# A change to a kernel

A Trainium2 kernel in raw Bass. Each change is traced through the code before it is run; then its result is given, and at the end why.

## The inputs

From the reference program:

~~~python
D_MODEL = 1024
BATCH = 1
SEQ = 256
DEPTH = 2
GRID_W = 64
CTX_LEN = 256
N_MOD = 9
D_FF = 2816
RMS_EPS = 1e-6
NEG_INF = -1e30
ROPE_THETA = 10000.0
N_MIX_GROUPS = 4
GROUP_W = D_MODEL // N_MIX_GROUPS
MIX_W = N_MIX_GROUPS * GROUP_W
MLA_HEADS = 4
MLA_NOPE = 64
MLA_ROPE = 32
MLA_V = GROUP_W // MLA_HEADS
MLA_Q_LORA = 256
MLA_KV_LORA = 128
MLA_QBLK = 128
NAT_HEADS = 4
NAT_HD = GROUP_W // NAT_HEADS
NAT_KR = 8
NAT_KC = 16
GDN_HEADS = 4
GDN_DK = 64
GDN_DV = GROUP_W // GDN_HEADS
GDN_CHUNK = 64
SSM_HEADS = 4
SSM_P = GROUP_W // SSM_HEADS
SSM_GROUPS = 2
SSM_STATE = 128
SSM_CHUNK = 128
CONV_K = 5
MLA_COLS = MLA_Q_LORA + MLA_KV_LORA + MLA_ROPE
NAT_COLS = 3 * GROUP_W
GDN_QK = GDN_HEADS * GDN_DK
GDN_QKV = 2 * GDN_QK + GDN_HEADS * GDN_DV
GDN_COLS = GDN_QKV + GROUP_W + 4 * GDN_HEADS
SSM_XBC = GROUP_W + 2 * SSM_GROUPS * SSM_STATE
SSM_COLS = GROUP_W + SSM_XBC + 2 * SSM_HEADS
IN_COLS = MLA_COLS + NAT_COLS + GDN_COLS + SSM_COLS
~~~

The reference program's inputs, by name, type and shape:

~~~text
x: float32 [1, 256, 1024]
c: float32 [1, 1024]
ctx: float32 [1, 256, 1024]
c_ctx: float32 [1024]
w_mod: float32 [2, 1024, 9216]
b_mod: float32 [2, 9216]
norm_g: float32 [2, 6, 1024]
ffn1_w1: float32 [2, 1024, 2816]
ffn1_w3: float32 [2, 1024, 2816]
ffn1_w2: float32 [2, 2816, 1024]
ffn2_w1: float32 [2, 1024, 2816]
ffn2_w3: float32 [2, 1024, 2816]
ffn2_w2: float32 [2, 2816, 1024]
w_in: float32 [2, 1024, 3256]
w_out: float32 [2, 1024, 1024]
mla_gq: float32 [2, 256]
mla_gkv: float32 [2, 128]
mla_wuq: float32 [2, 256, 384]
mla_wukv: float32 [2, 128, 512]
mla_gout: float32 [2, 256]
nat_rpb: float32 [2, 4, 15, 31]
nat_gout: float32 [2, 256]
gdn_conv_w: float32 [2, 5, 768]
gdn_a_log: float32 [2, 2, 4]
gdn_dt_bias: float32 [2, 2, 4]
gdn_gnorm: float32 [2, 64]
ssm_conv_w: float32 [2, 5, 768]
ssm_conv_b: float32 [2, 768]
ssm_a_log: float32 [2, 2, 4]
ssm_dt_bias: float32 [2, 2, 4]
ssm_d: float32 [2, 4]
ssm_gnorm: float32 [2, 256]
~~~

## The kernel

This version passes the check below. Parts that the changes do not touch are left out, as marked.

~~~python
from contextlib import ExitStack
import numpy as np
import concourse.bass as bass
from concourse import mybir
F32 = mybir.dt.float32
F32R = mybir.dt.float32r
ALU = mybir.AluOpType
ACT = mybir.ActivationFunctionType
AX = mybir.AxisListType.X
P = 128
RING = 4
# ... lines 12 to 22 stand in the diff
    c[:, C_IDENT:C_IDENT + P] = j == i
    c[:, C_ONES:C_ONES + P] = 1.0
    for d, keep in enumerate((j <= i, j >= i)):
        c[:, C_TRI + d * P:C_TRI + (d + 1) * P] = keep
        c[:, C_NEG + d * P:C_NEG + (d + 1) * P] = np.where(keep, 0.0, NEG)
    c[:, C_PAIR:C_PAIR + P] = (j // 64) == (i // 64)
    c[:, C_FLIP:C_FLIP + P] = (j // grid_w == i // grid_w) & (j % grid_w == grid_w - 1 - i % grid_w)
    q, k = grid_w - 1 - np.arange(P)[:, None] % grid_w, np.arange(grid_w)[None, :]
    first = np.clip(q - window // 2, 0, grid_w - window)
    c[:, C_NATM:C_NATM + grid_w] = np.where((k >= first) & (k < first + window), 0.0, NEG)
    quarter = rope // 4
    freqs = theta ** (-np.arange(quarter, dtype=np.float32) / quarter)
    pos = np.arange(lat)
    for h, p in enumerate((pos // grid_w, pos % grid_w)):
        ang = (p[None, :].astype(np.float32) * freqs[:, None]).astype(np.float32)
        for r in range(2):
            at = 64 + h * 2 * quarter + r * quarter
            c[at:at + quarter, C_COS:C_COS + lat] = np.cos(ang)
            c[at:at + quarter, C_SIN:C_SIN + lat] = np.sin(ang)
        for n in range(quarter):
# ... lines 43 to 55 stand in the diff
          ffn2_w1, ffn2_w3, ffn2_w2, w_in, w_out, mla_gq, mla_gkv, mla_wuq, mla_wukv, mla_gout, nat_rpb,
          nat_gout, gdn_conv_w, gdn_a_log, gdn_dt_bias, gdn_gnorm, ssm_conv_w, ssm_conv_b, ssm_a_log,
          ssm_dt_bias, ssm_d, ssm_gnorm):
    LAYERS, D, _ = w_in.shape
    KC = D // P
    FF = ffn1_w1.shape[2]
    FB = FF // P
    LAT, CTX = x.shape[1], ctx.shape[1]
    T = LAT + CTX
# ... lines 65 to 67 left out
    NH = 4
    ROWS, RW = 4, 64
    NT = T // P
    MLA_SCALE, NAT_SCALE, GDN_SCALE = 96 ** -0.5, 64 ** -0.5, 64 ** -0.5
    PARTS = 2
    HB = FB // PARTS
# ... lines 74 to 77 left out
    IN_WIDTH = [sum(w for _, w in ranges) for ranges in IN_PIECES]
# ... lines 79 to 99 left out
    for place, count in MOD_PLAN.items():
# ... lines 101 to 103 left out
    with es:
# ... lines 105 to 109 left out
        uT = sb("uT", [P, KC, T])
        cst = sb("cst", [P, C_END])
# ... lines 112 to 126 left out
        ps = [es.enter_context(nc.psum_tensor(f"bank{b}", [P, 512], F32)) for b in range(8)]
        sems = {}
        def sem(name):
            if name not in sems:
                sems[name] = es.enter_context(nc.semaphore(name))
            return sems[name]
        ident = cst[:, C_IDENT:C_IDENT + P]
# ... lines 134 to 139 left out
        def view(at, *shape, parts=slice(0, P)):
            n = int(np.prod(shape))
            v = arena[parts, at:at + n]
            if len(shape) == 1:
                return v
            names = "abcd"[:len(shape)]
            return v.rearrange(f"p ({' '.join(names)}) -> p {' '.join(names)}",
                               **{k: s for k, s in zip(names, shape)})
# ... lines 148 to 166 left out
        CIN = 4
# ... lines 168 to 177 left out
        natb = view(ATT + 9216, 2, NH, 256)
        att_sq = view(ATT, 2, NT, 256)
        k_tm = view(8288, NT, 256)
        v_tm = view(9312, NT, 256)
        x_tm = view(10336, NT, 256)
        b_tm = view(11360, NT, 256)
# ... lines 184 to 193 stand in the diff
        sdec = dec
        S_g = view(21600, 4, P)
        r_g = view(22112, 2, 256)
        vn_g = view(22624, 2, 256)
        kd_g = view(23136, 2, 256)
        tmp_g = view(23648, 2, 256)
        S_s = view(24160, 2, 256)
        tmp_s = view(24672, 2, 256)
        sc_s = uT[:, 4:6, :]
        xdt = uT[:, 6, :].rearrange("p (d n) -> p d n", d=2)
        xdc = uT[:, 7, :].rearrange("p (d n) -> p d n", d=2)
# ... lines 205 to 208 left out
        uTf = uT[:, :, :].rearrange("p k t -> p (k t)")
# ... lines 210 to 235 left out
            def link(ins):
                count[0] += 1
                ins.then_inc(s, 1)
                eng.wait_ge(s, count[0])
# ... lines 240 to 245 left out
        row_copied, row_turned, mod_copied = sem("row_copied"), sem("row_turned"), sem("mod_copied")
# ... lines 247 to 272 left out
        IN_LAST_UNIT = [max(n for n, unit in enumerate(UNITS) if unit[1] == j) for j in range(len(IN_PIECES))]
        CIN_UNIT = {d[1]: n for n, (_, _, _, _, d) in enumerate(UNITS) if d[0] == "cin"}
        B_TILE = (1, 0, 3, 2)
        def tile_of(d, n):
            return n if d == 0 else B_TILE[n]
        def att_units(l):
# ... lines 279 to 285 stand in the diff
            return KC * (4 * l + {0: 0, 1: 1, "out": 2, 2: 3}[j])
        def y_before(l, j):
            return (2 * PARTS + 1) * KC * l + (0, PARTS * KC, (PARTS + 1) * KC)[j]
        def halves(l, after):
            return (0, 1) if l < LAYERS - 1 or not after else (1,)
        def pre_halves(l, j):
# ... lines 292 to 296 left out
        def tiles_of(hs):
            return [2 * h + i for h in hs for i in range(2)]
# ... lines 299 to 305 left out
        def mix_pieces(l):
            counts = list(MIX_PIECES[l])
            counts[7:9] = [counts[7]] * NT + [counts[8]] * NT
            bounds = [MOD_FIRST["mix", l]]
            for count in counts:
                bounds.append(bounds[-1] + count)
            assert bounds[-1] == bounds[0] + MOD_PLAN["mix", l]
            pieces = list(zip(bounds, bounds[1:]))
            return {"in": pieces[0], "mla": pieces[1:3], "attention": pieces[3], "prep": pieces[4:7],
                    "invert": pieces[7:7 + NT], "scan": pieces[7 + NT:-1], "end": pieces[-1]}
        block = es.enter_context(nc.Block())
        @block.sync
        def _(sp):
            def piece(n, turn, srcs):
# ... lines 320 to 325 left out
                for dst, src in srcs:
                    sp.dma_start(dst, src).then_inc(weights_landed[n % RING], 16)
# ... lines 328 to 339 left out
            def mod_pieces(place, first=0, last=None):
                if place not in MOD_PLAN:
                    return
                for g in range(MOD_FIRST[place] + first, MOD_FIRST[place] + (last or MOD_PLAN[place])):
                    l, p = divmod(g, MOD_PIECES)
                    n = MOD_PIECE[g]
                    src = rows(w_mod[l])[:, :, p * 256:(p + 1) * 256]
                    piece(n, 0, [(cols(n, KC, 256)[:, h:h + 4, :], src[:, h:h + 4, :]) for h in (0, 4)])
            def up_srcs(w1, w3, part):
                def srcs(p, n):
                    dst = ring[:, n % RING, 0:2048].rearrange("p (w k n) -> p w k n", w=2, k=KC)
# ... lines 351 to 353 left out
            def down_srcs(w2, part):
                def srcs(p, n):
                    dst = cols(n, HB, P)
# ... lines 357 to 363 left out
            sp.dma_start(cst[:, :], consts[:, :]).then_inc(head_in, 16)
# ... lines 365 to 367 left out
            for t in range(NT):
                src = (ctx if t < 2 else x)[0, (t % 2) * P:(t % 2 + 1) * P, :]
                sp.dma_start(xin[:, t, :], src).then_inc(params_in, 16)
            dmas = NT
            for l in range(LAYERS):
# ... lines 373 to 385 left out
                for at, gp, sp_ in ((0, gdn_dt_bias, ssm_dt_bias), (16, gdn_a_log, ssm_a_log)):
                    for kind, par in enumerate((gp, sp_)):
                        dst = gpar[:, l, at:at + 16].rearrange("p (d k h) -> p d k h", d=2, k=2)[:, :, kind, :]
                        rows_of.append((dst, par[l].partition_broadcast(P)))
                rows_of.append((gpar[:, l, 32:36], ssm_d[l].partition_broadcast(P)))
                for dst, src in rows_of:
                    sp.dma_start(dst, src).then_inc(params_in, 16)
# ... lines 393 to 395 left out
            for l in range(LAYERS):
# ... lines 397 to 399 left out
                for j, ranges in enumerate(IN_PIECES):
                    n = FIRST_PIECE["in", l] + j
                    dst = cols(n, KC, IN_WIDTH[j])
# ... lines 403 to 414 left out
                with nc.allow_non_contiguous_dma(reason="Toeplitz expansion of the window bias"):
                    for t in range(2):
                        for rq in range(2):
                            for h in range(NH):
                                at = ((l * NH + h) * 15 + 7 - (2 * t + rq)) * 31 + 15 - (RW - 1)
                                src = bass.AP(nat_rpb.tensor, at, [(1, RW), (31, ROWS), (1, RW)])
                                dst = natb[rq * RW:(rq + 1) * RW, t, h, :].rearrange("p (r k) -> p r k", r=ROWS)
                                sp.dma_start(dst, src).then_inc(nat_bias_in, 16)
                mod_pieces(("mix", l), first=RING)
                for j in range(OUT_PIECES):
                    n = FIRST_PIECE["out", l] + j
                    dst = cols(n, KC, 256)
# ... lines 427 to 434 left out
        def _(pe):
# ... lines 436 to 438 left out
            def setup():
                pe.wait_ge(params_in, 16 * PARAM_DMAS)
                pe.wait_ge(mod_copied, START_EARLY)
# ... lines 442 to 453 left out
            def mod_work(first, last, banks=(6,)):
# ... lines 455 to 461 left out
                for g in range(first, last):
                    n = MOD_PIECE[g]
                    landed(n)
                    if g >= first + len(banks) or (g == first and g):
                        pe.wait_ge(mod_copied, g if g == first else g - len(banks) + 1)
                    for k in range(KC):
                        product = pe.matmul(ps[banks[(g - first) % len(banks)]][0:2, 256:512], scT[:, k, :],
                                            ring[:, n % RING, k * 256:(k + 1) * 256],
                                            start=k == 0, stop=k == KC - 1)
                    product.then_inc(pieces_done, 1)
# ... lines 472 to 490 left out
            def gap(l, j):
# ... lines 492 to 499 left out
                if m[0]:
                    mod_work(*m[2])
                    pe.wait_ge(mod_copied, m[2][0])
# ... lines 503 to 564 left out
            def mla_prep(l):
# ... lines 566 to 569 left out
                mods = mix_pieces(l)["mla"]
# ... lines 571 to 579 left out
                pe.wait_ge(mod_copied, mods[0][1])
# ... lines 581 to 655 left out
            def scan_prep(l):
# ... lines 657 to 673 left out
                for n, b in enumerate((4, 5, 6, 7, 8, 9, 2, 3)):
# ... lines 675 to 678 left out
                    for t in range(NT):
                        last = pe.transpose(ps[4 + n % 2][:, t * P:(t + 1) * P],
                                            convT[:, b, t * P:(t + 1) * P], ident)
                    last.then_inc(sem("tm_turned"), 1)
            def decays(bank, t, d, kind):
                last = pe.matmul(bank[:, :].rearrange("p (h n) -> p h n", h=NH), ident,
                                 negmask(d).unsqueeze(1).to_broadcast([P, NH, P]), start=True, stop=False,
                                 skip_group_check=True)
                for h in range(NH):
                    c0 = d * 8 + kind * 4 + h
                    last = pe.matmul(bank[:, h * P:(h + 1) * P],
                                     gates[:, 5, t, c0:c0 + 1].to_broadcast([P, P]), tri(d),
# ... lines 691 to 734 stand in the diff
                                                 start=True, stop=True)
                            last.then_inc(sem("tu_ready"), 1)
            def scan(l):
                for n in range(NT):
                    k = l * NT + n
                    ts = [tile_of(d, n) for d in range(2)]
# ... lines 741 to 751 left out
                    for d in range(2):
                        tk = slice(ts[d] * P, (ts[d] + 1) * P)
# ... lines 754 to 757 left out
                    for d in range(2):
                        decays(ps[6 + d], ts[d], d, 1).then_inc(sem("sgr_ready"), 1)
                    mods = mix_pieces(l)["scan"][n]
# ... lines 761 to 786 left out
                    pe.wait_ge(mod_copied, mods[1])
                    for d in range(2):
                        for h in range(NH):
                            hs = slice(h * 64, (h + 1) * 64)
# ... lines 791 to 833 left out
            pe.transpose(ps[1][:, 0:16], crow[0:16, :], ident[0:16, 0:16]).then_inc(cond_turned, 1)
# ... lines 835 to 840 left out
            pe.wait_ge(mod_copied, MOD_PLAN["start", 0])
# ... lines 842 to 862 left out
        def _(act):
            meet = meeting(act)
            link = linked(act, sem("act_link"))
            A = nc.scalar.activation
            def setup():
# ... lines 868 to 872 left out
                for m in range(KC):
                    act.wait_ge(setup_t, 2 + m)
                    A(xT[:, m, :], ps[(2 + m) % 8][:, :], ACT.Copy).then_inc(setup_copied, 1)
                for l in range(LAYERS):
                    link(A(gpar[:, l, 16:32], gpar[:, l, 16:32], ACT.Exp))
            def mod_work(first, last, banks=(6,)):
# ... lines 879 to 884 left out
                def copy_turned(g):
                    l, p = divmod(g, MOD_PIECES)
                    act.wait_ge(row_turned, g + 1)
                    A(modT[:, l, 2 * p:2 * p + 2, :],
                      ps[banks[(g - first) % len(banks)]][:, 256:260].rearrange("p (b v) -> p b v", b=2),
                      ACT.Copy).then_inc(mod_copied, 1)
# ... lines 891 to 896 left out
            def round_piece(n, turn, floats, high=wh):
                act.wait_ge(weights_landed[n % RING], 32 * (n // RING + 1) + 32 * turn)
                act.wait_ge(pieces_done, n - 1 + RING * turn)
                A(high[:, n % 2, 0:floats], ring[:, n % RING, 0:floats], ACT.Copy).then_inc(wh_ready, 1)
            def norm(n, t0):
                act.wait_ge(sums_ready, n + 1)
                A(rms[:, t0:T], ps[5][:, t0:T], ACT.Sqrt, bias=epsc[:, 0:1], scale=1.0 / D).then_inc(rms_ready, 1)
            def round_in_place(l, m):
                act.wait_ge(ul_ready, split_before(l, 1) + m + 1)
                A(uTh[:, m, :], uT[:, m, :], ACT.Copy).then_inc(uTh_ready, 1)
            def prenorm(l, j, piece=None):
                hs = pre_halves(l, j)
                t0 = HALF * hs[0]
                p = 3 * l + j
                for m in range(KC):
                    if p:
                        act.wait_ge(x_ready, 8 * (p - 1) + m + 1)
                    A(sq[:, m, t0:T], xT[:, m, t0:T], ACT.Square).then_inc(x_squared, 1)
# ... lines 915 to 920 left out
                for m in range(KC):
# ... lines 922 to 928 left out
                    A(uh[:, m, t0:T], uT[:, m, t0:T], ACT.Copy).then_inc(uh_ready, 1)
# ... lines 930 to 945 left out
            def ffn(l, f, hs):
                t0 = HALF * hs[0]
                i = 2 * l + f
                for part in range(PARTS):
                    u, d = FIRST_PIECE[f"up{part}", l, f], FIRST_PIECE[f"down{part}", l, f]
                    g0 = FB * i + HB * part
                    def up(turn, j, p):
# ... lines 953 to 958 left out
                        A(silu_t[:, j % 2, t0:T], ps[2 * (j % 2)][:, t0:T], ACT.Silu).then_inc(silu_done, 1)
                        act.wait_ge(gated, g0 + j + 1 + GATE_CREDIT + turn * RING)
                        A(hh[:, bass.ds(turn * RING + j, 1), t0:T], silu_t[:, j % 2, t0:T].unsqueeze(1),
                          ACT.Copy).then_inc(hh_ready, 1)
# ... lines 963 to 969 left out
            def proj(l):
# ... lines 971 to 982 left out
                for n, (kind, j, c0, w, (to, b)) in enumerate(UNITS):
# ... lines 984 to 988 left out
                    if to == "cin":
                        if b >= CIN:
                            act.wait_ge(conv_done, 12 * l + b - CIN + 1)
                        dst, src = cin[:, b % CIN, :, 2:258], bank[:, :].rearrange("p (s n) -> p s n", s=2)
                    elif to == "krT":
                        dst, src = krT[64:96, :], bank[64:96, :]
                    elif to in ("cT", "nqkT"):
                        dst, src = {"cT": cT, "nqkT": nqkT}[to][:, b, :], bank[:, :]
                        scale = NAT_SCALE if to == "nqkT" and b < 2 else 1.0
                    else:
                        dst = {"zgG": zgG, "zgS": zgS, "natv": natv}[to][:, b, :]
                        src = bank[:, 0:w]
                    A(dst, src, ACT.Copy, scale=scale).then_inc(proj_copied, 1)
# ... lines 1002 to 1004 left out
            def mla_prep(l):
                for b in range(3):
                    A(csq[:, b, :], cT[:, b, :], ACT.Square).then_inc(sem("c_squared"), 1)
# ... lines 1008 to 1011 left out
                mods = mix_pieces(l)["mla"]
                mod_work(*mods[0], banks=(6, 4))
                for h in range(NH):
                    act.wait_ge(sem("mla_q"), NH * l + h + 1)
                    A(mqT[0:96, h, :], ps[h][0:96, :], ACT.Copy, scale=MLA_SCALE).then_inc(sem("mla_q_copied"), 1)
# ... lines 1017 to 1041 left out
            def scan_prep(l):
                shares = mix_pieces(l)["prep"]
                A(qksq[:, :, :], convT[:, 0:4, :], ACT.Square).then_inc(sem("qk_squared"), 1)
# ... lines 1045 to 1052 left out
                A(gates[:, 7, :, 0:8], zgG[:, :, 256:264], ACT.Exp, scale=-1.0).then_inc(sem("gate_exp"), 1)
                act.wait_ge(sem("gate_w"), l + 1)
                A(gates[:, 4], gates[:, 3], ACT.Ln).then_inc(sem("gate_ln"), 1)
                mod_work(*shares[1])
                act.wait_ge(sem("gates_cumulated"), l + 1)
                A(gates[:, 2:5], gates[:, 8:11], ACT.Exp).then_inc(sem("decays_ready"), 1)
                mod_work(*shares[2])
                for n in range(8):
                    act.wait_ge(sem("tm_turned"), 8 * l + n + 1)
                    dst = (v_tm, v_tm, x_tm, x_tm, b_tm, b_tm, k_tm, k_tm)[n]
                    A(dst[:, :, (n % 2) * P:(n % 2 + 1) * P],
                      ps[4 + n % 2][:, :].rearrange("p (t n) -> p t n", t=NT), ACT.Copy
                      ).then_inc(sem("tm_copied"), 1)
            def exps(bank, dst, t, d, kind, s):
                for h in range(NH):
                    c0 = d * 8 + kind * 4 + h
                    last = A(dst[:, d, h * P:(h + 1) * P], bank[:, h * P:(h + 1) * P], ACT.Exp,
                             bias=gates[:, 1, t, c0:c0 + 1])
                last.then_inc(s, 1)
            def invert(l):
                for t in range(NT):
                    w0 = (l * NT + t) * 2
                    for d in range(2):
# ... lines 1076 to 1088 stand in the diff
                    for d in range(2):
                        act.wait_ge(sem("sgr_ready"), 2 * k + d + 1)
                        if n:
                            act.wait_ge(sem("sc_ready"), k)
                        exps(ps[6 + d], sdec, tile_of(d, n), d, 1, sem("sdec_ready"))
                    mods = mix_pieces(l)["scan"][n]
                    mod_work(*mods, banks=(4,))
                mod_work(*mix_pieces(l)["end"], banks=(6, 4))
                act.wait_ge(sem("scan_sums"), l + 1)
                A(std[:, 0:16], small[:, 32:48], ACT.Sqrt, bias=epsc[:, 0:1], scale=1.0 / 64)
                A(std[:, 16:24], small[:, 48:56], ACT.Sqrt, bias=epsc[:, 0:1], scale=1.0 / 128
                  ).then_inc(sem("scan_std"), 1)
                t0 = HALF * halves(l, True)[0]
                for b in range(4):
                    act.wait_ge(sem("scan_feature_major"), 4 * l + b + 1)
                    at = (195, 195, 193, 194)[b]
                    A(uT[:, 4 + b, t0:T], ps[b][:, t0:T], ACT.Copy, scale=prm[:, l, at:at + 1])
            def out_proj(l, hs):
                t0 = HALF * hs[0]
                for j in range(OUT_PIECES):
                    round_piece(FIRST_PIECE["out", l] + j, 0, 2048)
                    if j == 0:
                        for m in range(KC):
                            A(uh[:, m, t0:T], uT[:, m, t0:T], ACT.Copy).then_inc(uh_ready, 1)
            def store():
                for i in range(4):
                    act.wait_ge(sem("out_turned"), i + 1)
                    A(view(i * 512, 512), ps[i][:, :], ACT.Copy).then_inc(sem("out_copied"), 1)
# ... lines 1117 to 1145 left out
        def _(dve):
            meet = meeting(dve)
            link = linked(dve, sem("dve_link"))
            V = nc.vector
            TT, STT, TS = V.tensor_tensor, V.scalar_tensor_tensor, V.tensor_scalar
            def wide(a, n):
                return a.unsqueeze(len(a.shape)).to_broadcast([*a.shape, n])
            def heads(a):
                return a.rearrange("p (h n) -> p h n", h=NH)
            def setup():
                V.memset(epsc[:, 0:1], EPS)
                V.memset(epsc[:, 1:2], EPS * GDN_SCALE ** -2).then_inc(sem("const_set"), 1)
                for n in range(GATE_CREDIT):
                    V.memset(small[:, 52 + n:53 + n], 0.0).then_inc(gated, 1)
                    V.memset(small[:, 54 + n:55 + n], 0.0).then_inc(hl_ready, 1)
                for n in range(Y_CREDIT):
                    V.memset(small[:, 56 + n:57 + n], 0.0).then_inc(y_copied, 1)
# ... lines 1163 to 1173 left out
            def pre_gains(l, j):
                dve.wait_ge(mod_copied, MOD_PIECES * l + 12 * j + 8)
# ... lines 1176 to 1179 left out
                V.memset(small[:, 58:59], 0.0).then_inc(mod_ready, 1)
            def post_gains(l, j):
                dve.wait_ge(mod_copied, MOD_PIECES * l + 12 * j + 12)
# ... lines 1183 to 1192 left out
            def prenorm(l, j):
# ... lines 1194 to 1200 left out
                for m in range(KC + 2):
                    if m < KC:
                        TT(uT[:, m, t0:T], xT[:, m, t0:T], rms[:, t0:T], ALU.mult).then_inc(x_scaled, 1)
                    if 1 <= m <= KC:
                        dve.wait_ge(x_scaled, 8 * p + m)
                        b = m - 1
                        TS(uT[:, b, CTX:T], uT[:, b, CTX:T], gpre[:, j, b, 1:2],
                           modT[:, l, 3 * j * KC + b, 1:2], ALU.mult, ALU.add).then_inc(u_dve, 1)
# ... lines 1209 to 1213 left out
            def y_block(q, m, y1, at, more=0):
# ... lines 1215 to 1218 left out
                TT(yacc[:, at[1]:T], yacc[:, at[1]:T], ysq[:, at[1]:T], ALU.add).then_inc(y_summed, 1)
# ... lines 1220 to 1235 left out
            def ffn(l, f, hs):
# ... lines 1237 to 1239 left out
                for part in range(PARTS):
# ... lines 1241 to 1256 left out
                    if part == PARTS - 1:
                        V.memset(yacc[:, :], 0.0).then_inc(y_summed, 1)
                    def down(turn, j, p):
# ... lines 1260 to 1266 left out
                        if part == 0:
                            V.tensor_copy(y, bank).then_inc(y_copied, 1)
                        else:
                            TT(y, y, bank, ALU.add).then_inc(y_copied, 1)
# ... lines 1271 to 1274 left out
            def conv(l):
                dve.wait_ge(pads_zero, l + 1)
                for j in range(len(IN_PIECES)):
                    if j + 1 < len(IN_PIECES):
                        split_in(l, j + 1)
                    for b in [unit[4][1] for unit in UNITS if unit[1] == j and unit[4][0] == "cin"]:
                        dve.wait_ge(proj_copied, NU * l + CIN_UNIT[b] + 1)
                        src = cin[:, b % CIN, :, :]
                        dst = convT[:, b, :].rearrange("p (s n) -> p s n", s=2)
                        w0 = 120 + b if b < 6 else 150 + b - 6
# ... lines 1285 to 1291 left out
            def mla_prep(l):
# ... lines 1293 to 1298 left out
                for h in range(NH):
                    dve.wait_ge(sem("mla_k"), NH * l + h + 1)
                    V.tensor_copy(mkT[0:64, h, :], ps[4 + h][0:64, :]).then_inc(sem("mla_k_copied"), 1)
# ... lines 1302 to 1320 left out
                TT(nb, nb, mask, ALU.add).then_inc(sem("bias_masked"), 1)
            def attention(l):
# ... lines 1323 to 1331 left out
                def copy(u):
# ... lines 1333 to 1337 left out
                    V.tensor_copy(probT[:, u % 2, 0:n], ps[2 + u % 2][:, 0:n]).then_inc(sem("att_turned_copied"), 1)
# ... lines 1339 to 1361 left out
                V.tensor_reduce(sums, att_sq[:, :, a:a + n, :], AX, ALU.add).then_inc(sem("att_sums"), 1)
# ... lines 1363 to 1368 left out
            def scan_prep(l):
                G = [gates[:, i] for i in range(12)]
# ... lines 1371 to 1378 left out
                STT(G[1], G[0], -1.0, G[0], ALU.mult, ALU.max).then_inc(sem("gate_abs"), 1)
                dve.wait_ge(sem("gate_exp"), l + 1)
                link(TS(G[3], G[2], 1.0, None, ALU.add))
                V.memset(small[:, 59:60], 0.0).then_inc(sem("gate_w"), 1)
# ... lines 1383 to 1385 left out
                link(TT(G[5], G[5], G[6], ALU.mult))
                link(STT(G[5], G[0], 0.0, G[5], ALU.max, ALU.add))
                dve.wait_ge(sem("gate_ln"), l + 1)
                link(TT(G[6], G[5], G[4], ALU.add))
                TT(G[5], G[6], gpar[:, l, 16:32].unsqueeze(1).to_broadcast([P, NT, 16]), ALU.mult
                   ).then_inc(sem("g_ready"), 1)
                link(TS(G[7][:, :, 0:8], G[7][:, :, 0:8], 1.0, None, ALU.add))
                link(V.reciprocal(G[7][:, :, 0:8], G[7][:, :, 0:8]))
# ... lines 1394 to 1396 left out
                link(V.tensor_copy(G[8], cum))
                TS(G[1], cum, -1.0, None, ALU.mult)
                V.tensor_copy(G[10], tot)
                link(TT(G[9], tot, G[8], ALU.subtract))
                V.memset(small[:, 59:60], 0.0).then_inc(sem("gates_cumulated"), 1)
                dve.wait_ge(sem("qk_std"), 4 * (l + 1))
                link(V.reciprocal(qksq[:, :, :], qksq[:, :, :]))
                for b in range(4):
                    TT(convT[:, b, :], convT[:, b, :], qksq[:, b, :], ALU.mult).then_inc(sem("qk_normed"), 1)
            def invert(l):
                for t in range(NT):
                    w0 = (l * NT + t) * 2
# ... lines 1409 to 1443 stand in the diff
                for par in range(2):
                    at = slice(64 * par, 64 * par + 64)
                    for n in range(NT):
                        for d in range(2):
                            src = gates[at, 4, tile_of(d, n), d * 8:d * 8 + 4].rearrange("p (h r) -> p h r", r=2)
                            last = V.tensor_copy(gl[at, n, d, :], src[:, :, par])
                link(last)
                for n in range(NT):
# ... lines 1452 to 1455 left out
                    if n:
                        dve.wait_ge(sem("ks_ready"), l * (NT - 1) + n)
                        for d in range(2):
                            last = TT(heads(tmp_g[:, d, :]), heads(ps[0][:, d * 256:d * 256 + 256]),
                                      wide(gate(2, d, 0), 64), ALU.mult)
                        link(last)
                    for d in range(2):
                        if n:
                            last = TT(r_g[:, d, :], v_tm[:, ts[d], :], tmp_g[:, d, :], ALU.subtract)
# ... lines 1465 to 1525 left out
            def add_out(n, ts, out_tm, from_state, within, tmp, egc, done):
                for d in range(2):
                    o = slice(d * 256, d * 256 + 256)
                    first = n % 2 == 0
                    dst = out_tm[:, ts[d], :]
# ... lines 1531 to 1540 left out
            def out_proj(l, hs):
# ... lines 1542 to 1548 left out
                V.memset(yacc[:, :], 0.0).then_inc(y_summed, 1)
                for m in range(KC):
# ... lines 1551 to 1555 left out
                    V.tensor_copy(y, ps[Y_BANKS[m % 2]][:, t0:T]).then_inc(y_copied, 1)
# ... lines 1557 to 1561 left out
            for l in range(LAYERS):
# ... lines 1563 to 1573 left out
                invert(l)
# ... lines 1575 to 1582 left out
        def _(pool):
            meet = meeting(pool)
            G = nc.gpsimd
            def wide(a, n):
                return a.unsqueeze(len(a.shape)).to_broadcast([*a.shape, n])
            def heads(a):
                return a.rearrange("p (h n) -> p h n", h=NH)
            meet()
            for l in range(LAYERS):
                pool.wait_ge(u_dve, 8 * (3 * l + 2))
                G.memset(cin[:, :, :, 0:2], 0.0)
                G.memset(cin[:, :, :, 258:260], 0.0).then_inc(pads_zero, 1)
# ... lines 1595 to 1615 stand in the diff
                for n in range(NT):
                    k = l * NT + n
                    if n:
                        pool.wait_ge(sem("ys_ready"), k)
                    for d in range(2):
                        t = tile_of(d, n)
                        G.tensor_tensor(heads(xdt[:, d, :]), heads(x_tm[:, t, :]),
                                        wide(gates[:, 6, t, d * 8 + 4:d * 8 + 8], 64), ALU.mult
                                        ).then_inc(sem("xdt_ready"), 1)
                        pool.wait_ge(sem("xdt_ready"), 2 * k + d + 1)
                        last = G.tensor_tensor(heads(xdc[:, d, :]), heads(xdt[:, d, :]),
                                               wide(gates[:, 3, t, d * 8 + 4:d * 8 + 8], 64), ALU.mult)
# ... lines 1628 to 1630 left out
                    for d in range(2):
                        t = tile_of(d, n)
                        last = G.tensor_tensor(heads(kd_g[:, d, :]), heads(k_tm[:, t, :]),
                                               wide(gates[:, 3, t, d * 8:d * 8 + 4], 64), ALU.mult)
# ... lines 1635 to 1657 left out
~~~

## The check

Each version is built for the chip and then run in the instruction-level simulator with its race detector on. The run must end, and the outputs must be finite and agree with the reference within bounds. A version can fail by a data race, a semaphore race, a deadlock, NaN or inf, wrong values, a read of memory that it has not written, or a refusal by the build. The simulator fills memory that was never written with NaN and refuses most reads of bytes that still belong to an earlier tile.

## Change 1, to the kernel above

~~~diff
--- before.py
+++ after.py
@@ -12,11 +12,12 @@
 SLOT = 8 * 272
 EPS = 1e-6
 NEG = -1e30
-N_LEVELS = 7
+LEVELS = (5, 6)
 C_IDENT, C_ONES, C_TRI, C_NEG, C_HALF, C_NATM = 0, 128, 256, 512, 768, 896
 C_COS, C_SIN, C_ROT, C_PAIR, C_LEV = 960, 1216, 1472, 1504, 1632
-C_FLIP = C_LEV + 2 * N_LEVELS * P
-C_END = C_FLIP + P
+C_FLIP = C_LEV + 2 * len(LEVELS) * P
+C_DIR = C_FLIP + P
+C_END = C_DIR + 2
 def constants(grid_w, window, theta, rope, lat):
     c = np.zeros((P, C_END), np.float32)
     j, i = np.arange(P)[:, None], np.arange(P)[None, :]
@@ -43,13 +44,15 @@
             a, b = h * 2 * quarter + n, h * 2 * quarter + quarter + n
             c[64 + b, C_ROT + a] = -1.0
             c[64 + a, C_ROT + b] = 1.0
+    c[:, C_DIR] = np.arange(P) % 32 < 16
+    c[:, C_DIR + 1] = np.arange(P) % 32 >= 16
     for d in range(2):
-        for s in range(N_LEVELS):
+        for level, s in enumerate(LEVELS):
             size = 1 << s
             same = (j // (2 * size)) == (i // (2 * size))
             lo, hi = (j // size) % 2 == 0, (i // size) % 2 == 1
             m = same & (lo & hi if d == 0 else ~lo & ~hi)
-            at = C_LEV + (d * N_LEVELS + s) * P
+            at = C_LEV + (d * len(LEVELS) + level) * P
             c[:, at:at + P] = m
     return c
 def trunk(nc, out, consts, x, c, ctx, c_ctx, w_mod, b_mod, norm_g, ffn1_w1, ffn1_w3, ffn1_w2,
@@ -184,10 +187,14 @@
         AT = view(12384, 2, NT, NH * P)
         UT = view(16480, 2, NT, NH * P)
         dec = view(20576, 2, NH * P)
-        LT = view(21600, 2, NH * P)
-        Tm = view(22624, 2, NH * P)
-        P1 = view(23648, 2, NH * P)
-        XT = view(24672, 2, NH * P)
+        LT = view(21600, 2, NT, NH * P)
+        lane_a = view(25696, 32, 32)
+        lane_b = view(26720, 32, 32)
+        lane_c = view(27744, 32, 32)
+        lane_p = view(28768, 256)
+        Tms = view(20576, 2, NH * P), view(26720, 2, NH * P)
+        P1 = uT[:, 4:6, :]
+        XT = uT[:, 6:8, :]
         qksq = view(12384, 4, T)
         o_tm = view(2048, NT, 256)
         y_tm = view(3072, NT, 256)
@@ -279,7 +286,8 @@
             tiles = range(NT) if l < LAYERS - 1 else (2, 3)
             return [(mx, t, h) for mx in range(2) for t in tiles for h in range(NH)]
         ATT_BEFORE = [sum(len(att_units(i)) for i in range(l)) for l in range(LAYERS + 1)]
-        NLV = N_LEVELS - 1
+        NLV = len(LEVELS)
+        KK_BANKS, DECAY_BANKS = ((0, 1), (6, 7)), (2, 3, 5)
         Y_BANKS = (4, 7)
         Y_CREDIT, GATE_CREDIT = 2, 2
         def split_before(l, j):
@@ -691,44 +699,47 @@
                                      start=False, stop=h == NH - 1, skip_group_check=True)
                 return last
             def invert(l):
+                mods = mix_pieces(l)["invert"]
                 for t in range(NT):
                     w0 = (l * NT + t) * 2
-                    if t:
-                        pe.wait_ge(sem("lt_ready"), w0)
-                    mods = mix_pieces(l)["invert"]
+                    if t >= 2:
+                        pe.wait_ge(sem("lt_ready"), w0 - 2)
                     for i, blk in enumerate((2, 0)):
                         for h in range(NH):
                             at = slice(64 * (h % 2), 64 * (h % 2) + 64)
-                            last = pe.matmul(ps[h % 2][:, (2 * i + h // 2) * P:(2 * i + h // 2 + 1) * P],
+                            last = pe.matmul(ps[KK_BANKS[t % 2][h % 2]][:, (2 * i + h // 2) * P:(2 * i + h // 2 + 1) * P],
                                              convT[at, 2 + h // 2, t * P:(t + 1) * P],
                                              convT[at, blk + h // 2, t * P:(t + 1) * P], start=True, stop=True)
                     last.then_inc(sem("kk_ready"), 1)
                     for d in range(2):
-                        if t:
-                            pe.wait_ge(sem("tu_done"), (w0 - 2) * N_LEVELS + 2 * (N_LEVELS - 1) + d + 1)
-                        decays(ps[2 + d], t, d, 0).then_inc(sem("gr_ready"), 1)
+                        if 2 * t + d >= 3:
+                            pe.wait_ge(sem("dec_ready"), w0 + d - 2)
+                        decays(ps[DECAY_BANKS[(2 * t + d) % 3]], t, d, 0).then_inc(sem("gr_ready"), 1)
                     mod_work(*mods[t], banks=(4,))
-                    for s in range(N_LEVELS):
-                        c0 = w0 * N_LEVELS + 2 * s
-                        c1 = w0 * NLV + 2 * (s - 1)
+                pe.wait_ge(mod_copied, mods[NT - 1][1])
+                pe.wait_ge(sem("lt_ready"), (l + 1) * NT * 2)
+                for t in range(NT):
+                    w0 = (l * NT + t) * 2
+                    for s in range(NLV):
+                        c0 = w0 * NLV + 2 * s
                         for d in range(2):
+                            if s == 0:
+                                pe.wait_ge(sem("tu_set"), l * NT + t + 1)
+                            else:
+                                pe.wait_ge(sem("tu_done"), c0 - 2 + d + 1)
                             pe.wait_ge(sem("xt_ready"), c0 + d + 1)
-                            if s:
+                            for h in range(NH):
+                                hs = slice(h * P, (h + 1) * P)
+                                last = pe.matmul(ps[2 + d][:, hs], XT[:, d, hs], Tms[t % 2][:, d, hs],
+                                                 start=True, stop=True)
+                            last.then_inc(sem("p1_ready"), 1)
+                        for d in range(2):
+                            pe.wait_ge(sem("p1_copied"), c0 + d + 1)
+                            if t and s == 0:
                                 pe.wait_ge(sem("tu_done"), c0 - 2 + d + 1)
                             for h in range(NH):
                                 hs = slice(h * P, (h + 1) * P)
-                                last = pe.matmul(ps[2 + d][:, hs], XT[:, d, hs],
-                                                 Tm[:, d, hs] if s else ident, start=True, stop=True)
-                            last.then_inc(sem("p1_ready"), 1)
-                        if s == 0:
-                            continue
-                        if s == 1:
-                            pe.wait_ge(mod_copied, mods[t][1])
-                        for d in range(2):
-                            pe.wait_ge(sem("p1_copied"), c1 + d + 1)
-                            for h in range(NH):
-                                hs = slice(h * P, (h + 1) * P)
-                                if s < N_LEVELS - 1:
+                                if s < NLV - 1:
                                     pe.matmul(ps[4 + d][:, hs], UT[:, d, t, hs], P1[:, d, hs],
                                               start=True, stop=True)
                                 last = pe.matmul(ps[6 + d][:, hs], P1[:, d, hs], UT[:, d, t, hs],
@@ -1076,13 +1087,37 @@
                         act.wait_ge(sem("gr_ready"), w0 + d + 1)
                         if t:
                             act.wait_ge(sem("lt_ready"), w0 - 2 + d + 1)
-                        exps(ps[2 + d], dec, t, d, 0, sem("dec_ready"))
+                        exps(ps[DECAY_BANKS[(2 * t + d) % 3]], dec, t, d, 0, sem("dec_ready"))
                     mod_work(*mix_pieces(l)["invert"][t], banks=(4,))
-                    for s in range(1, N_LEVELS):
-                        c0 = w0 * N_LEVELS + 2 * s
+                    act.wait_ge(sem("lt_ready"), w0 + 2)
+                    for q in range(4):
+                        o = slice(32 * q, 32 * q + 32)
+                        at = lane_a[o, :, :].rearrange("p i (d t h) -> p d t h i", d=2, t=NT)
+                        last = A(at[:, :, t], LT[o, :, t, :].rearrange("p d (h n) -> p d h n", h=NH)[:, :, :, o],
+                                 ACT.Copy)
+                    last.then_inc(sem("diag_copied"), 1)
+                def spread(dst, src, t):
+                    for q in range(4):
+                        o = slice(32 * q, 32 * q + 32)
+                        at = src[o, :, :].rearrange("p x (d t h) -> p d t h x", d=2, t=NT)
+                        last = A(dst.rearrange("p d (h n) -> p d h n", h=NH)[o, :, :, o], at[:, :, t], ACT.Copy)
+                    return last
+                def place(t):
+                    spread(UT[:, :, t, :], lane_c, t)
+                    act.wait_ge(sem("tm_zero"), NT * l + t + 1)
+                    spread(Tms[t % 2], lane_a, t).then_inc(sem("tu_set"), 1)
+                act.wait_ge(sem("lanes_turned"), l + 1)
+                act.wait_ge(sem("ut_zero"), l + 1)
+                place(0)
+                for t in range(NT):
+                    w0 = (l * NT + t) * 2
+                    for s in range(NLV):
+                        c0 = w0 * NLV + 2 * s
                         for d in range(2):
                             act.wait_ge(sem("p1_ready"), c0 + d + 1)
                             A(P1[:, d, :], ps[2 + d][:, :], ACT.Copy).then_inc(sem("p1_copied"), 1)
+                        if s == 0 and t + 1 < NT:
+                            place(t + 1)
             def scan(l):
                 for n in range(NT):
                     k = l * NT + n
@@ -1409,35 +1444,46 @@
                     dve.wait_ge(sem("kk_ready"), l * NT + t + 1)
                     for d in range(2):
                         dve.wait_ge(sem("dec_ready"), w0 + d + 1)
-                        if t:
-                            dve.wait_ge(sem("xt_ready"), (w0 - 2) * N_LEVELS + 2 * (N_LEVELS - 1) + d + 1)
                         def parity(a, par):
                             return a.rearrange("p (i r n) -> p r i n", r=2, n=P)[:, par]
                         for par in range(2):
                             TT(parity(AT[:, d, t, :], par), parity(dec[:, d, :], par),
-                               ps[par][:, 256:512].rearrange("p (i n) -> p i n", i=2), ALU.mult)
+                               ps[KK_BANKS[t % 2][par]][:, 256:512].rearrange("p (i n) -> p i n", i=2), ALU.mult)
                         beta = gates[:, 7, t, d * 4:d * 4 + 4]
-                        link(TT(heads(LT[:, d, :]), heads(dec[:, d, :]), wide(beta, P), ALU.mult))
+                        link(TT(heads(LT[:, d, t, :]), heads(dec[:, d, :]), wide(beta, P), ALU.mult))
                         for par in range(2):
-                            last = TT(parity(LT[:, d, :], par), parity(LT[:, d, :], par),
-                                      ps[par][:, 0:256].rearrange("p (i n) -> p i n", i=2), ALU.mult)
+                            last = TT(parity(LT[:, d, t, :], par), parity(LT[:, d, t, :], par),
+                                      ps[KK_BANKS[t % 2][par]][:, 0:256].rearrange("p (i n) -> p i n", i=2), ALU.mult)
                         last.then_inc(sem("lt_ready"), 1)
-                    for s in range(N_LEVELS):
-                        c0 = w0 * N_LEVELS + 2 * s
-                        c1 = w0 * NLV + 2 * (s - 1)
+                lanes(l)
+                for t in range(NT):
+                    w0 = (l * NT + t) * 2
+                    for s in range(NLV):
+                        c0 = w0 * NLV + 2 * s
                         for d in range(2):
-                            if s == 0:
-                                eye = ident.unsqueeze(1).to_broadcast([P, NH, P])
-                                dve.wait_ge(sem("p1_ready"), c0 + d + 1)
-                                TT(heads(Tm[:, d, :]), eye, heads(ps[2 + d][:, :]), ALU.subtract)
-                                TT(heads(UT[:, d, t, :]), eye, heads(XT[:, d, :]), ALU.subtract
-                                   ).then_inc(sem("tu_done"), 1)
-                                continue
-                            dve.wait_ge(sem("tu_ready"), c1 + d + 1)
-                            if s < N_LEVELS - 1:
-                                TT(Tm[:, d, :], Tm[:, d, :], ps[4 + d][:, :], ALU.subtract)
+                            dve.wait_ge(sem("tu_ready"), c0 + d + 1)
+                            if s < NLV - 1:
+                                TT(Tms[t % 2][:, d, :], Tms[t % 2][:, d, :], ps[4 + d][:, :], ALU.subtract)
                             TT(UT[:, d, t, :], UT[:, d, t, :], ps[6 + d][:, :], ALU.subtract
                                ).then_inc(sem("tu_done"), 1)
+            def lanes(l):
+                flat = [a.rearrange("p a b -> p (a b)") for a in (lane_a, lane_b, lane_c)]
+                V.memset(flat[2], 0.0)
+                dve.wait_ge(sem("diag_copied"), NT * (l + 1))
+                link(V.transpose(flat[1], flat[0]))
+                link(TT(lane_a[:, :, :], lane_b[:, :, :], lane_b[:, ::-1, ::-1], ALU.add))
+                link(V.memset(flat[2][:, 0:1024:33], 1.0))
+                for j in range(31):
+                    n, w = 31 - j, j + 1
+                    product = lane_p[:, 0:n * w].rearrange("p (x c) -> p x c", x=n)
+                    link(TT(product, wide(lane_a[:, w:32, j], w),
+                            lane_c[:, j:j + 1, 0:w].to_broadcast([P, n, w]), ALU.mult))
+                    link(TT(lane_c[:, w:32, 0:w], lane_c[:, w:32, 0:w], product, ALU.subtract))
+                link(TS(flat[1], flat[2], cst[:, C_DIR:C_DIR + 1], None, ALU.mult))
+                link(STT(lane_b[:, :, :], lane_c[:, ::-1, ::-1], cst[:, C_DIR + 1:C_DIR + 2], lane_b[:, :, :],
+                         ALU.mult, ALU.add))
+                V.transpose(lane_a[:, :, :], lane_b[:, :, :].rearrange("p x c -> p c x"))
+                V.transpose(flat[2], flat[1]).then_inc(sem("lanes_turned"), 1)
             def scan(l):
                 gl = std[:, 32:48].rearrange("p (t d h) -> p t d h", t=NT, d=2)
                 link(V.memset(S_g[:, :, :], 0.0))
@@ -1595,21 +1641,23 @@
                 meet()
                 meet()
                 meet()
+                G.memset(UT[:, :, :, :], 0.0).then_inc(sem("ut_zero"), 1)
+                pool.wait_ge(sem("lt_ready"), (l + 1) * NT * 2)
+                G.memset(Tms[0][:, :, :], 0.0).then_inc(sem("tm_zero"), 1)
+                pool.wait_ge(sem("lanes_turned"), l + 1)
+                G.memset(Tms[1][:, :, :], 0.0).then_inc(sem("tm_zero"), 1)
                 for t in range(NT):
                     w0 = (l * NT + t) * 2
-                    for s in range(N_LEVELS):
-                        c0 = w0 * N_LEVELS + 2 * s
+                    if t >= 2:
+                        pool.wait_ge(sem("tu_done"), (w0 - 2) * NLV)
+                        G.memset(Tms[t % 2][:, :, :], 0.0).then_inc(sem("tm_zero"), 1)
+                    for s in range(NLV):
+                        c0 = w0 * NLV + 2 * s
                         for d in range(2):
-                            if s == 0:
-                                pool.wait_ge(sem("lt_ready"), w0 + d + 1)
-                                if t:
-                                    pool.wait_ge(sem("p1_ready"), c0 - 2 + d + 1)
-                            else:
+                            if t or s:
                                 pool.wait_ge(sem("p1_ready"), c0 - 2 + d + 1)
-                                if s == 1:
-                                    pool.wait_ge(sem("tu_done"), c0 - 2 + d + 1)
-                            at = C_LEV + (d * N_LEVELS + s) * P
-                            G.tensor_tensor(heads(XT[:, d, :]), heads(LT[:, d, :]),
+                            at = C_LEV + (d * NLV + s) * P
+                            G.tensor_tensor(heads(XT[:, d, :]), heads(LT[:, d, t, :]),
                                             cst[:, at:at + P].unsqueeze(1).to_broadcast([P, NH, P]), ALU.mult
                                             ).then_inc(sem("xt_ready"), 1)
                 meet()
~~~

### Trace

1. Hunks in order.
   - Constants: seven levels become (5, 6), and two columns at C_DIR are added.
   - Views: LT gets a tile axis. `lane_a`, `lane_b`, `lane_c`, `lane_p` are new. Tms[0] lies on `dec`, Tms[1] on lane_b. P1 and XT move to uT[:, 4:8].
   - NLV is 2, and there are tables for the kk and decay banks.
   - PE: one loop for kk/decays/mod_work, then one for the levels.
   - ACT: diagonal copies, `spread`, `place`.
   - DVE: LT per tile, `lanes`, level updates.
   - Pool: memsets of UT and Tms, XT for two levels.
   - New semaphores: diag_copied, lanes_turned, ut_zero, tm_zero, tu_set.

2. Sizes.
   - LT is 2·4·512 = 4096, covering 21600..25696. lane_a ends at 26720, lane_b at 27744, lane_c at 28768, lane_p at 29024.
   - Tms[1] at 26720 holds 1024 and is exactly lane_b. Tms[0] at 20576 is exactly dec.
   - `product` needs (31-j)(j+1), at most 16·16 = 256, which fits lane_p.
   - cst shrinks by 1278 columns. The arena's length and its residents above 25696 stand in left-out lines, so that point stays unseen.

3. Is the block inverse right?
   - ACT writes lane_a[p=j, i, c] with c = 16d+4t+h, 32 lanes, from the diagonal blocks of LT[j, i].
   - `V.transpose(flat[1], flat[0])` works on 32×32 blocks, as the Trainium skill's VectorE page says, giving lane_b[c, i, j] = L[i, j].
   - For d=1, L is upper, so adding the doubly reversed copy puts its reverse in the strictly lower part. For d=0 the lower part receives the reverse of zeros, since exp of -1e30 is 0.
   - The diagonal is polluted, but `lane_a[:, w:32, j]` with w=j+1 never reads it.
   - `0:1024:33` gives 32 ones.
   - j=0: 31 rows, width 1. j=15: 16×16. j=30: one row, width 31. Row j is final when used, so this is forward substitution for (I+L)C=I.

4. Return path.
   - C_DIR is 1 where p%32<16, which are the d=0 lanes. TS keeps those, and STT adds the reversed C on the others, so lane_b[c,i,j]=T[i,j].
   - The rearranged transpose has block index j, giving lane_a[i, j, c]=T[i,j], which is Tm. The flat one gives lane_c[j, i, c], which is UT.
   - `spread` shapes are [32, 2, 4, 32] on both sides, starting at partitions 0, 32, 64, 96. The operands are SBUF fp32 with three free dims.
   - Levels 5 and 6 then join 32→64→128, with masks at C_LEV+(2d+s)·128 written and read under the same formula.

5. Do the DVE chains in `lanes` need more waits? The first memset of lane_c has no link, but the linked transpose and TT stand between it and the write of ones, and the queue is strict FIFO. Each product is linked before the subtraction, and each subtraction before the next product. TS and STT are linked, and both final transposes only read lane_b. lanes_turned sits on the last one.

6. First-phase banks.
   - kk uses (0,1) for even tiles and (6,7) for odd. At t=2 PE waits lt_ready ≥ w0-2 = 8l+2, so tile 0 is read out.
   - Decay index 2t+d uses banks 2,3,5,2,3,5,2,3. Index 3 waits dec_ready ≥ 8l+1, so index 0 is read out. Index 7 waits 8l+5, so index 4 is read out.
   - mod_work stays in bank 4, which the table avoids.

7. Bank 5 at index 2 has no wait, and scan_prep's last transpose lands in ps[5] for ACT to copy. Is that ordered? The t=0 mod_work likewise reaches bank 4 with no printed wait on tm_copied. PE's order between scan_prep and invert is in left-out lines; pool's three consecutive `meet()` calls suggest a rendezvous there. Not provable either way; it stays a risk.

8. Removed waits. DVE's wait on xt_ready guarded the single LT, which is now per tile. ACT still waits lt_ready before overwriting dec. ACT's diagonal copy follows `act.wait_ge(sem("lt_ready"), w0 + 2)`. The count diag_copied reaches 4(l+1), matching DVE's wait.

9. Level loop, l=0.
   - t=0,s=0: PE waits tu_set 1 and xt_ready 1, 2, then writes ps[2], ps[3]. lt_ready 8 shows every decay there was consumed.
   - ACT copies to P1, and p1_copied 1, 2 release banks 4..7. Bank 4 is covered by mod_copied, bank 5 by lt_ready through dec_ready, banks 6,7 by lt_ready.
   - s=1 waits tu_done 1, 2, so Tms and UT are updated. It rewrites ps[2+d], which p1_copied already released.
   - t=1,s=0: c0=4, and `if t and s == 0` waits tu_done 3, 4 before banks 6,7 are rewritten. Bank 4+d was read before tu_done 1, 2.
   - t=3,s=1: c0=14, final counts 16. The next layer starts at w0·NLV=16, so the counts meet.

10. XT: pool waits p1_ready c0-2+d+1, the previous reader of XT[d]. P1: the next p1_ready comes from a PE matmul after those reading P1, and matmuls complete in program order.

11. Tms reuse.
   - Tms[0] is cleared after lt_ready 8, so dec is dead. Tms[1] is cleared after lanes_turned, so lane_b is dead.
   - At t=2 pool waits tu_done 4 (tile 0 whole), at t=3 it waits 8.
   - ACT place(t) waits tm_zero 4l+t+1, and ut_zero precedes the first UT spread. lane_a and lane_c stay untouched while ACT reads them.

12. Is there a cycle? ACT in place(2) blocks on tm_zero 3. Pool reaches that memset after XT for (t=1,s=1), which needs p1_ready of (1,0), already met, and tu_done 4. Neither depends on ACT's next step. place(3) likewise needs only tile 1. In phase one ACT copies mods before its lt_ready wait, and DVE waits on no mod. The chain drains.

13. uT[:, 4:8] is used by sc_s, xdt and xdc only after pool's meet following the loop. Scan writes over LT's area are likewise after invert. Any earlier use through uTf is unseen.

14. Operand form. Negative steps and a strided 3-D transpose input on DVE are element steps along a partition. Whether the builder takes fp32 transposes of that shape the Trainium skill does not say. No printed line contradicts it.

15. Weighing. No certain fault was met. The remaining risks are the left-out arena residents, the bank-5 handover and the transpose forms. The riskiest new access is Tms[1] over lane_b, closed by `pool.wait_ge(sem("lanes_turned"), l + 1)` ahead of its memset. The forecast is that the version will pass; failing that, a race is likeliest.

Verdict before the run: it passes the check (chance of passing: 75 in 100).

### Result

The version passed the check. It also gave the right result on a Trainium2 chip.

## Why change 1 passed

A near version failed with a data race:

~~~text
PsumBankConflict: PSUM bank conflict (core 0): PE WRITE(bank6) and the earlier DVE READ(bank6) both use PSUM bank 6, partitions 0-31, and nothing orders them: the earlier instruction is DVE instruction #573 and engine PE is only synchronized with DVE instructions through #572.
Prior Instruction I-16009 : DVE TensorTensor wait:S[tu_ready]>=3 out=[dt.float32@arena_set+16480:[[29184, 128], [1, 512]]] in=[dt.float32@arena_set+16480:[[29184, 128], [1, 512]], dt.float32@bank6_set:[[512, 128], [1, 512]]] op=AluOpType.subtract  update:S[tu_done]++1
[cut]
~~~

From that version to this one:

~~~diff
--- before.py
+++ after.py
@@ -48,10 +48,10 @@
     c[:, C_DIR + 1] = np.arange(P) % 32 >= 16
     for d in range(2):
-        for i, s in enumerate(LEVELS):
+        for level, s in enumerate(LEVELS):
             size = 1 << s
             same = (j // (2 * size)) == (i // (2 * size))
             lo, hi = (j // size) % 2 == 0, (i // size) % 2 == 1
             m = same & (lo & hi if d == 0 else ~lo & ~hi)
-            at = C_LEV + (d * len(LEVELS) + i) * P
+            at = C_LEV + (d * len(LEVELS) + level) * P
             c[:, at:at + P] = m
     return c
@@ -736,4 +736,6 @@
                         for d in range(2):
                             pe.wait_ge(sem("p1_copied"), c0 + d + 1)
+                            if t and s == 0:
+                                pe.wait_ge(sem("tu_done"), c0 - 2 + d + 1)
                             for h in range(NH):
                                 hs = slice(h * P, (h + 1) * P)
~~~

The easiest place to break is the move from one tile's levels to the next. At t=0, s=1 (c0=2), DVE subtracts `ps[6 + d]` from UT and raises `tu_done` to 3 and 4. At t=1, s=0 (c0=4), PE writes `ps[6 + d]` again. Its other waits there (`tu_set`, `xt_ready`, `p1_copied`) cover Tms, XT and P1, and none covers that DVE read.

The added `if t and s == 0` wait asks `tu_done` for 4-2+0+1=3 and then 4, exactly those reads.

The near version lacked it. Its message names a DVE subtract waiting `tu_ready` >= 3, writing the tile at arena offset 16480 (UT, d=0, t=0) and reading bank 6. That is t=0, s=1, d=0. The PE write is not printed in full; it is likely the t=1, s=0, d=0 product.

The deciding rule is in the message and in the Trainium skill's PSUM page: two engines on one bank and quadrant need ordering.

The near version also reused `i` as the level counter, which overwrote the column index array used in the masks. What values that alone gives was not run.

The trace in hindsight. Step 9 decided it: "waits tu_done 3, 4 before banks 6,7 are rewritten", the line whose absence raced. Step 7 rested on left-out lines and guessed from the `meet()` calls; step 13 also rested partly on unseen uses of uT. The pass settles, for the simulator, the bank-5 and bank-4 handover and the builder's acceptance of the reversed and rearranged transpose operands. The arena doubt of step 2 closes on size: the message shows a row of 29184 elements, and `lane_p` ends at 29024. The right result on the chip shows the operand forms work there in that run.

To carry over. When a change makes the first level of a tile reuse PSUM banks that the last level of the previous tile filled, check that the first trip also waits on the consumer's semaphore, with the count of that last read, unless an earlier wait already covers it.
